# A change to a kernel

A Trainium2 kernel in Tile for eight cores. Each change is traced through the code before it is run; then its result is given, and at the end why.

## The inputs

From the reference program:

~~~python
D_MODEL = 1024
BATCH = 1
SEQ = 128
DEPTH = 2
DEC_BATCH = 1
DEC_SEQ = 512
PAST_LEN = 128
GRID_W = 64
HEAD_DIM = 64
N_HEADS = 8
N_KV_HEADS = 2
GROUP = N_HEADS // N_KV_HEADS
ATTN_W = N_HEADS * HEAD_DIM
KV_W = N_KV_HEADS * HEAD_DIM
WINDOW = 128
BLOCK = 128
HY_W = 512
FILT_EMB = 33
FILT_BANDS = (FILT_EMB - 1) // 2
FILT_HIDDEN = 64
D_FF = 2816
CONV_W = 3
ROPE_BASE = 10000.0
LN_EPS = 1e-5
DEEPNORM_ALPHA = (2 * DEPTH) ** 0.25
DEEPNORM_BETA = (8 * DEPTH) ** -0.25
IN_COLS = ATTN_W + 2 * KV_W + 3 * HY_W + 2 * D_MODEL
SPLITS = [ATTN_W, ATTN_W + KV_W, ATTN_W + 2 * KV_W, ATTN_W + 2 * KV_W + 3 * HY_W,
          ATTN_W + 2 * KV_W + 3 * HY_W + D_MODEL]
kernel_name = 'hybrid_dit_swa_hyena_deepnorm_step'
~~~

The reference program's inputs, by name, type and shape, before any split over the cores:

~~~text
x_prompt: bfloat16 [1, 128, 1024]
x_sample: bfloat16 [1, 512, 1024]
cache_k: bfloat16 [1, 2, 128, 2, 64]
cache_v: bfloat16 [1, 2, 128, 2, 64]
c: bfloat16 [1, 1024]
c_ctx: bfloat16 [1024]
w_ada: bfloat16 [2, 1024, 6144]
b_ada: bfloat16 [2, 6144]
w_in: bfloat16 [2, 1024, 4352]
attn_sink: bfloat16 [2, 8]
hy_conv_w: bfloat16 [2, 3, 1536]
hy_conv_b: bfloat16 [2, 1536]
filt_w1: bfloat16 [2, 33, 64]
filt_b1: bfloat16 [2, 64]
filt_freq1: bfloat16 [2, 64]
filt_w2: bfloat16 [2, 64, 64]
filt_b2: bfloat16 [2, 64]
filt_freq2: bfloat16 [2, 64]
filt_w3: bfloat16 [2, 64, 1024]
hy_bias: bfloat16 [2, 512]
w_pa: bfloat16 [2, 512, 1024]
w_pb: bfloat16 [2, 512, 1024]
w_out: bfloat16 [2, 1024, 1024]
ln1_g: bfloat16 [2, 1024]
ln1_b: bfloat16 [2, 1024]
w_up: bfloat16 [2, 1024, 5632]
ffn_conv_w: bfloat16 [2, 3, 2816]
ffn_conv_b: bfloat16 [2, 2816]
w_down: bfloat16 [2, 2816, 1024]
ln2_g: bfloat16 [2, 1024]
ln2_b: bfloat16 [2, 1024]
~~~

## The kernel

This version passes the check below. Parts that the changes do not touch are left out, as marked.

~~~python
import math
import numpy as np
import concourse.bass as bass
from concourse import mybir
BF = mybir.dt.bfloat16
F32 = mybir.dt.float32
I32 = mybir.dt.int32
AF = mybir.ActivationFunctionType
OP = mybir.AluOpType
AX = mybir.AxisListType
import ml_dtypes
BF_NP = ml_dtypes.bfloat16
# ... lines 13 to 35 left out
def _tables():
    t = {}
    t["ident"] = np.eye(128).astype(BF_NP)
    sel = np.zeros((4, 2, 128), np.float32)
    sel[2:4, 0] = 1.0
    sel[0, 1] = 1.0
    t["sel"] = sel.astype(BF_NP)
# ... lines 43 to 68 left out
    C, S = dft(512)
# ... lines 70 to 106 left out
UCH = [(0, 384), (384, 640)]
DCH = [(0, 383), (383, 640)]
# ... lines 109 to 113 left out
def kernel(tc, ins, outs):
# ... lines 115 to 118 left out
    mm_ = nc.tensor.matmul
    V = nc.vector
    S = nc.scalar
# ... lines 122 to 124 left out
    with es:
        P1 = es.enter_context(tc.sbuf_pool(name="p1", bufs=1))
        P2 = es.enter_context(tc.sbuf_pool(name="p2", bufs=2))
        PW = es.enter_context(tc.sbuf_pool(name="pw", bufs=1))
        PA = es.enter_context(tc.sbuf_pool(name="pa", bufs=2))
# ... lines 130 to 157 left out
        cst = {}
        def load_const(nm, shape, view, dt=BF):
            t = P1.tile(shape, dt, name="c_" + nm)
            dma(t[:], view)
            cst[nm] = t
# ... lines 163 to 174 left out
        def vrow(r, n, w0, w1, src):
            t, o = (vb1, 0) if r < 8 else (vb2, 8)
            dma(t[2 * (r - o):2 * (r - o) + 2 * n, w0:w1], src, nc.gpsimd)
# ... lines 178 to 214 left out
        def load_win_c(l, t, cols):
            src = ins["w_in"][l].rearrange("(k p) n -> p k n", p=128)
            for o, off in cols:
                dma(t[:, :, o:o + 64], src[:, :, bass.ds(off, 64)])
        def load_win_r(l, t):
            load_win_c(l, t, ((128, pid * 64 + 1280), (192, pid * 64 + 768), (0, kvh * 64 + 512), (64, pid * 64)))
        def load_win_b(l, t):
            src = ins["w_in"][l].rearrange("(k p) n -> p k n", p=128)
            dma(t[:, :, 384:512], src[:, :, bass.ds(pid * 128 + 2304, 128)])
            dma(t[:, :, 512:640], src[:, :, bass.ds(pid * 128 + 3328, 128)])
# ... lines 225 to 233 left out
        for j, nm in enumerate(("filt_b1", "filt_freq1", "filt_b2", "filt_freq2")):
# ... lines 235 to 237 left out
        V.tensor_tensor(out=cT[:, 2:4, :], in0=cF[:], in1=cT[:, 0:2, :], op=OP.subtract)
# ... lines 239 to 243 left out
        for c in (2, 8):
            V.tensor_scalar(out=vta[:, c:c + 2], in0=vta[:, c:c + 2], scalar1=1.0, scalar2=None, op0=OP.add)
        V.tensor_scalar(out=vta[:, 4:6], in0=vta[:, 4:6], scalar1=0.5, scalar2=None, op0=OP.mult)
# ... lines 247 to 265 left out
        def ada_chunk(l, s):
            ps = psum("sm")
            for k in range(8):
                mm_(ps[:, 0:2], ada_t[l, s][:, k, :], cT[:, 0:2, k], start=k == 0, stop=False)
                mm_(ps[:, 0:2], ada_t[l, s][:, k, :], cT[:, 2:4, k], start=False, stop=k == 7)
            b = vta[:, 2 * s + l:2 * s + l + 1]
            if s < 2 and l == 0:
                V.tensor_scalar(out=modv[l][:, s, :], in0=ps[:, 0:2], scalar1=b, scalar2=None, op0=OP.add)
            else:
                S.activation(modv[l][:, s, :], ps[:, 0:2], AF.Identity, scale=0.5 if s == 2 else 1.0, bias=b)
        ab = {}
        def affine(l, which_ln, lm, ssc, ssh):
# ... lines 278 to 281 left out
            for w in range(2):
                S.activation(t[:, 1, w:w + 1], modv[lm][:, ssc, w:w + 1], AF.Identity, scale=vcol(b, l), bias=modv[lm][:, ssh, w:w + 1])
# ... lines 284 to 291 left out
        def corr(l, which_ln, W, nc_, qs=(0, 1), late=None):
# ... lines 293 to 298 left out
            for q in qs:
                ps = psum("at")
                for k in range(8):
                    mm_(ps[0:40, :h], E[:, k, :], W[:, k, q * h:(q + 1) * h], start=k == 0, stop=k == 7)
# ... lines 303 to 307 left out
        def corr_mm(ps, p, key, o, c0, c1):
            sg = segs(c0, c1)
            for i, (s0, s1, w) in enumerate(sg):
                mm_(ps[0:p, s0 - c0:s1 - c0], crt[key][w][:, o:o + p], lnr["rw"][c0][:, s0 - c0:s1 - c0], start=False, stop=True, skip_group_check=True)
# ... lines 312 to 325 left out
        for c0, c1, w in segs(0, 383) + segs(383, 640):
            i = V.tensor_scalar(out=h_sb[:, c0:c1], in0=xp[:, c0:c1], scalar1=modv[0][:, 1, w:w + 1],
                                scalar2=modv[0][:, 0, w:w + 1], op0=OP.mult, op1=OP.add)
# ... lines 329 to 331 left out
        def pair(nm, ch):
            return [P1.tile([128, 8, c1 - c0], BF, name=f"{nm}{i}") for i, (c0, c1) in enumerate(ch)]
        e1 = [pair("e1a", [(0, 384), (383, 640)]), pair("e1b", DCH)]
        ex, e3, e4 = pair("e2", [(0, 384), (383, 640)]), pair("e3", UCH), pair("e4", UCH)
        e2 = [ex[0], ex[1][:, :, 0:256]]
        eu = [pair("e5", DCH), e1[0], ex]
# ... lines 338 to 341 left out
        def gather(dst, src, pattern="R p f -> S p R f", mode="repeat"):
            cc, sems = cc_box
            s = sems.pop(0)
            inc = cc.remote_dma_broadcast_einops(dst, src, remote_sem=s, **{mode: pattern})
# ... lines 346 to 371 left out
        def filt_mlp(l, a):
# ... lines 373 to 375 left out
            for h in range(2):
                if a == 0:
                    mm_(ps[h * 64:(h + 1) * 64, 0:384], w1f[:], cst["feats"][:, h * 384:(h + 1) * 384], start=True, stop=True)
                else:
                    mm_(ps[h * 64:(h + 1) * 64, 0:384], w2f[h * 64:(h + 1) * 64, :], h0[h * 64:(h + 1) * 64, :], start=True, stop=True)
            u = P2.tile([128, 384], F32, name="fu", tag="t1", bufs=3)
            V.tensor_scalar(out=u[:, :384], in0=ps[:, :384], scalar1=fq[:, 2 * a:2 * a + 1],
                            scalar2=fq[:, 2 * a + 1:2 * a + 2], op0=OP.mult, op1=OP.add)
            rn = P2.tile([128, 512], F32, name="frn", tag="t2", bufs=1)
            V.tensor_scalar(out=rn[:, :384], in0=u[:, :384], scalar1=M, scalar2=None, op0=OP.add)
            V.scalar_tensor_tensor(out=u[:, :384], in0=rn[:, :384], scalar=-M, in1=u[:, :384], op0=OP.add, op1=OP.subtract)
# ... lines 387 to 392 left out
            S.activation(h, u[:, :384], AF.Sin, scale=-2 * math.pi)
        def filt_w3(l):
# ... lines 395 to 399 left out
            for q in range(5):
                h, c = divmod(q * 128, 384)
                o = psB[:, c:c + 128] if h else psA[:, c:c + 128]
                mm_(o, h2[h * 64:(h + 1) * 64, c:c + 128], w3v[h * 64:(h + 1) * 64], start=True, stop=True)
            wv = cst["win"]
            V.tensor_tensor(out=hw[:, 0:3, :], in0=psA[:, 0:384].rearrange("p (a b) -> p a b", a=3), in1=wv[:, 0:3, :], op=OP.mult)
            V.tensor_tensor(out=hw[:, 3:5, :], in0=psB[:, 0:256].rearrange("p (a b) -> p a b", a=2), in1=wv[:, 3:5, :], op=OP.mult)
            for i in (0, 1):
                V.tensor_tensor(out=hw[0:1, i, 0:64], in0=hw[0:1, i, 0:64], in1=hyb[:, l, :], op=OP.add)
            hsd = P1.tile([128, 2, 5, 64], BF, name="fhsd", tag="fhsd")
            V.tensor_tensor(out=hsd[:, 0], in0=hw[:, :, 0:64], in1=hw[:, :, 64:128], op=OP.add)
            V.tensor_tensor(out=hsd[:, 1], in0=hw[:, :, 64:128], in1=hw[:, :, 0:64], op=OP.subtract)
            fst[l] = hsd
        def filt_dft(l):
            hsd = fst[l]
            ps = psum("mm")
            D = cst["dft"]
            for cs in range(2):
                for j in range(4):
                    o = cs * 256 + j * 64
                    for i in range(4):
                        mm_(ps[:, o:o + 64], D[:, cs, i, j * 128:(j + 1) * 128], hsd[:, cs, 1 + i, :], start=i == 0, stop=i == 3)
            g = P1.tile([128, 768], F32, name=f"GG{l}", tag="GG")
            S.copy(g[:, 0:512], ps[:])
            V.tensor_copy(g[:, 512:768], ps[:, 0:256])
            GG[l] = g
            ps = psum("mm")
            Dp = cst["dftp"]
            for cs in range(2):
                mm_(ps[:, cs * 64:cs * 64 + 64], Dp[:, cs, :], hsd[:, cs, 0, :], start=True, stop=True)
            g = P1.tile([128, 192], F32, name=f"GGp{l}", tag="GGp")
            V.tensor_copy(g[:, 0:128], ps[:, 0:128])
            V.tensor_copy(g[:, 128:192], ps[:, 0:64])
            GGp[l] = g
# ... lines 434 to 453 left out
        def load_up(l):
            t = PW.tile([128, 8, 704], BF, name="wup", tag="wup")
            src = ins["w_up"][l].rearrange("(k p) n -> p k n", p=128)
            dma(t[:, :, 0:352], src[:, :, bass.ds(pid * 352, 352)])
# ... lines 458 to 460 left out
        def load_up2(l, t):
            src = ins["w_up"][l].rearrange("(k p) n -> p k n", p=128)
            dma(t[:, :, 352:704], src[:, :, bass.ds(pid * 352 + 2816, 352)])
        def load_dn(l):
            t2 = PW.tile([128, 8, 3, 128], BF, name="wdn", tag="wdn")
            src = ins["w_down"][l].rearrange("(r q) n -> q r n", q=352)
            for i in range(3):
                p = 128 if i < 2 else 96
                dma(t2[0:p, :, i, :], src[i * 128:i * 128 + p])
# ... lines 470 to 478 left out
        def ln_stats(yf, parts, eslot):
# ... lines 480 to 482 left out
            for i, (t, sq, c0) in enumerate(tl):
                mm_(ps[:, i:i + 1], yf[:, t:t + 128], onesd[:], start=True, stop=True)
            for i, (t, sq, c0) in enumerate(tl):
                mm_(ps[:, m + i:m + i + 1], sq[:, t - c0:t - c0 + 128], onesd[:], start=True, stop=True)
# ... lines 487 to 489 left out
        lnr = {"rw": {}}
        def ln_chain(m, eslot, rows=True):
            sm = P2.tile([128, 10], F32, name="lsm", tag="lsm")
            marks["chain"] = V.tensor_reduce(out=sm[:, 0:2 * m], in_=eslot[:, :, 0:2 * m].rearrange("p r f -> p f r"), axis=AX.X, op=OP.add)
# ... lines 494 to 496 left out
            sc = P2.tile([128, 5, 4], BF, name="lsc", tag="lsc")
            V.scalar_tensor_tensor(out=sqm, in0=mu, scalar=-1.0, in1=mu, op0=OP.mult, op1=OP.mult)
            if rows:
                V.tensor_copy(sc[:, 0:m, 0], mu)
            V.tensor_tensor(out=ve, in0=sqm, in1=sm[:, m:2 * m], op=OP.add)
            V.tensor_scalar(out=ve, in0=ve, scalar1=0.0, scalar2=EPS, op0=OP.max, op1=OP.add)
            wi = P2.tile([128, 5], I32, name="lwi", tag="lwi")
            V.tensor_scalar(out=wi[:, 0:m], in0=ve.bitcast(I32), scalar1=1, scalar2=None, op0=OP.logical_shift_right)
            V.tensor_scalar(out=y0.bitcast(I32), in0=wi[:, 0:m], scalar1=-1.0, scalar2=float(0x5F3759DF), op0=OP.mult, op1=OP.add)
            V.tensor_tensor(out=q, in0=y0, in1=y0, op=OP.mult)
            V.tensor_scalar(out=ys, in0=y0, scalar1=0.375, scalar2=None, op0=OP.mult)
            V.tensor_tensor(out=w1, in0=q, in1=ve, op=OP.mult)
            V.scalar_tensor_tensor(out=q, in0=w1, scalar=-10.0 / 3.0, in1=w1, op0=OP.add, op1=OP.mult)
            V.scalar_tensor_tensor(out=r, in0=q, scalar=5.0, in1=ys, op0=OP.add, op1=OP.mult)
            if not rows:
                V.scalar_tensor_tensor(out=w[:, 5, 0:m], in0=mu, scalar=-1.0, in1=r, op0=OP.mult, op1=OP.mult)
                return w
            V.tensor_copy(sc[:, 0:m, 2], r)
            V.tensor_tensor(out=sc[:, 0:m, 1], in0=ve, in1=r, op=OP.mult)
            V.tensor_tensor(out=sc[:, 0:m, 3], in0=r, in1=sc[:, 0:m, 2], op=OP.subtract)
            return sc
        def ln_rows(sc, ranges):
            c0 = ranges[0][0]
            tl = lntiles(c0, ranges[-1][1])
            n = ranges[-1][1] - c0
            pt = psum("at", BF, 1024)
            for i, t in enumerate(tl):
                nc.tensor.transpose(pt[0:4, i * 128:(i + 1) * 128], sc[:, i, :], ident[:])
            rw = P2.tile([4, 640], BF, name="rw", tag="rw")
            m = len(tl)
            f = m if tl[-1] - c0 == (m - 1) * 128 else m - 1
            V.tensor_copy(rw[:, :f * 128], pt[0:4, :f * 128])
            if f < m:
                V.tensor_copy(rw[:, f * 128:n], pt[0:4, m * 128 - (n - f * 128):m * 128])
            return rw, c0, ranges
        def ln_rows2(t):
            rw, c0, ranges = t
            for r0, r1 in ranges:
# ... lines 535 to 545 stand in the diff
            return t1
        rbc = P1.tile([128, 640], F32, name="rbc")
        def scale_a(yf, c0, c1, abt, hdst):
            for s0, s1, w in segs(c0, c1):
                V.tensor_scalar(out=hdst[:, s0:s1], in0=yf[:, s0:s1], scalar1=abt[:, 0, w:w + 1], scalar2=None, op0=OP.mult)
        def prompt_view(t):
            return t
        layer_w = {}
# ... lines 554 to 572 stand in the diff
                corr_mm(ps, 128, (0, 2), j * 128, c0, c1)
            def ev(out, p0, p1, s0, s1, eng):
                if l:
                    V.tensor_tensor(out=out, in0=ps[p0:p1, s0 - c0:s1 - c0], in1=rbc[p0:p1, s0:s1], op=OP.mult)
                elif eng == 0:
                    S.copy(out, ps[p0:p1, s0 - c0:s1 - c0])
                else:
                    V.tensor_copy(out, ps[p0:p1, s0 - c0:s1 - c0])
            if j == 0:
                ev(B["kq"][:, c0:c1], 0, 128, c0, c1, 0)
                for s0, s1, w in segs(c0, c1):
                    if w == 1:
                        S.copy(B["q"][:, s0:s1], B["kq"][64:128, s0:s1])
                        continue
                    ns = s1 - s0
                    cos = cst["cos"][:, s0 - 128:s1 - 128]
                    if l:
                        cr = P2.tile([128, 260], F32, name="cr", tag="cr", bufs=1)
                        nc.gpsimd.tensor_tensor(out=cr[:, :ns], in0=cos, in1=rbc[:, s0:s1], op=OP.mult)
                        cos = cr[:, :ns]
                    pr = psum("at")
                    mm_(pr[:, :ns], cst["rot"][:], B["kq"][:, s0:s1], start=True, stop=True)
                    ta = P2.tile([128, 384], F32, name="ra", tag="t1", bufs=3)
                    V.tensor_tensor(out=ta[:, :ns], in0=ps[:, s0 - c0:s1 - c0], in1=cos, op=OP.mult)
                    tb = P2.tile([128, 512], F32, name="rb", tag="t2", bufs=1)
                    V.tensor_tensor(out=tb[:, :ns], in0=pr[:, :ns], in1=cst["sin"][:, s0 - 128:s1 - 128], op=OP.mult)
                    V.tensor_tensor(out=B["k"][:, s0:s1], in0=ta[0:64, :ns], in1=tb[0:64, :ns], op=OP.add)
                    nc.gpsimd.tensor_tensor(out=B["q"][:, s0:s1], in0=ta[64:128, :ns], in1=tb[64:128, :ns], op=OP.add)
            elif j == 1:
                for s0, s1, w in segs(c0, c1):
                    ev(zb1[:, zc(s0):zc(s1 - 1) + 1], 0, 128, s0, s1, 0)
            elif j == 2:
                for s0, s1, w in segs(c0, c1):
                    ev(zb2[:, zc(s0):zc(s1 - 1) + 1], 0, 64, s0, s1, 1)
                if l:
                    t = P2.tile([128, 384], F32, name="uvt", tag="t1", bufs=3)
                    S.copy(t[64:128, :n], ps[64:128, :n])
                    nc.gpsimd.tensor_tensor(out=B["uv"][64:128, c0:c1], in0=t[64:128, :n], in1=rbc[64:128, c0:c1], op=OP.mult)
                else:
                    ev(B["uv"][64:128, c0:c1], 64, 128, c0, c1, 0)
            else:
                src = ps[:, :n]
                if l:
                    t = P2.tile([128, 384], F32, name="gt", tag="t1", bufs=3)
# ... lines 617 to 623 stand in the diff
        cwt = [None, None]
        def conv_diags(l):
            t = P1.tile([128, 9, 128], BF, name="cw", tag="cw")
            for r in range(3):
                nc.gpsimd.tensor_scalar(out=t[:, r, :], in0=ident[:], scalar1=vcol(r, l), scalar2=None, op0=OP.mult)
                nc.gpsimd.tensor_scalar(out=t[0:64, 3 + r, 0:64], in0=ident[0:64, 0:64], scalar1=vcol(4 + r, l, 0, 64), scalar2=None, op0=OP.mult)
            cwt[l] = t
        def ffn_diags(l):
            t = P1.tile([128, 9, 128], BF, name="fcw", tag="cw")
            for i in range(3):
                p = 128 if i < 2 else 96
                for r in range(3):
                    nc.gpsimd.tensor_scalar(out=t[0:p, 3 * i + r, 0:p], in0=ident[0:p, 0:p], scalar1=vcol(8 + 3 * i + r, l, 0, p), scalar2=None, op0=OP.mult)
            cwt[l] = t
        def table(func):
            S.activation(dmy[:], onesdf[:], func)
        def conv(l, B, c0, c1):
            n = c1 - c0
            t = cwt[l]
            p1 = psum("mm")
            p2 = psum("mm")
            for s0, s1, w in segs(c0, c1):
                a = zc(s0)
                m = s1 - s0
                for r in range(3):
                    mm_(p1[:, s0 - c0:s1 - c0], t[:, r, :], zb1[:, a + r - 1:a + r - 1 + m], start=r == 0, stop=r == 2)
                for r in range(3):
                    mm_(p2[0:64, s0 - c0:s1 - c0], t[0:64, 3 + r, 0:64], zb2[:, a + r - 1:a + r - 1 + m], start=r == 0, stop=r == 2)
            S.activation(B["xx"][:, c0:c1], p1[:, :n], AF.Identity, bias=vcol(3, l))
            V.scalar_tensor_tensor(out=B["uv"][0:64, c0:c1], in0=p2[0:64, :n], scalar=vcol(7, l, 0, 64), in1=B["xx"][0:64, c0:c1],
                                   op0=OP.add, op1=OP.mult)
        def uv_trans(l, B, b0, b1):
            tp = psum("at", BF, 1024)
            m = b1 - b0
            for i in range(m):
                nc.tensor.transpose(tp[:, i * 128:(i + 1) * 128], B["uv"][:, (b0 + i) * 128:(b0 + i + 1) * 128], ident[:])
            V.tensor_copy(B["uvT"][:, b0:b1, :], tp[:, 0:m * 128].rearrange("p (a b) -> p a b", b=128))
        hst = {}
        def hy_dft(l, B, sample):
# ... lines 663 to 665 left out
            for cs in range(2):
                for j in range(nf):
                    o = cs * wd + j * 64
                    for i in range(nf):
                        lhs = cst["dft"][:, cs, i, j * 128:(j + 1) * 128] if sample else cst["dftp"][:, cs, :]
                        mm_(ps[:, o:o + 64], lhs, B["uvT"][:, (1 if sample else 0) + i, 0:64], start=i == 0, stop=i == nf - 1)
            hst[sample] = ps
        def hy_prod(l, B, sample):
# ... lines 674 to 681 left out
            (nc.gpsimd if sample else V).tensor_tensor(out=yf[:, 0, :wd], in0=p1[:, :wd], in1=p1[:, wd:2 * wd], op=OP.add)
# ... lines 683 to 685 left out
        def hy_idft_mm(l, B, sample):
# ... lines 687 to 690 left out
            for cs in range(2):
                for j in range(nf):
                    rhs = cst["idft"][:, cs, j, :] if sample else cst["dftp"][:, 2 + cs, :]
                    mm_(py[64:128, :n], yf[:, cs, j * 64:(j + 1) * 64], rhs, start=(cs == 0 and j == 0), stop=(cs == 1 and j == nf - 1))
# ... lines 695 to 699 left out
        def att_scores(l, B, bs):
            ckT, cv = layer_w[l]["ctx"]
            st = []
            for b in bs:
                ps = psum("mm")
                if b < 0:
                    nk = 1
                    mm_(ps[:, 0:128], B["q"][:, 0:128], B["kq"][0:64, 0:128], start=True, stop=True)
                    vs = [B["uvT"][:, 0, 64:128]]
                else:
# ... lines 710 to 712 left out
                    first = True
                    if b > 0:
                        mm_(ps[:, 128:256], ident[:], cst["mask"][:, 0:128], start=True, stop=False, skip_group_check=True)
                        first = False
                    if b < 3:
                        mm_(ps[:, (nk - 1) * 128:nk * 128], ident[:], cst["mask"][:, 128:256], start=first, stop=False, skip_group_check=True)
                    mm_(ps[:, 0:128], q, ckT[:], start=False, stop=False, skip_group_check=True)
                    mm_(ps[:, 128:nk * 128], q, B["k"][:, 128 + lo * 128:128 + hi * 128], start=False, stop=True, skip_group_check=True)
# ... lines 721 to 723 left out
        def att_soft(l, st):
            nb = len(st)
            sm = P2.tile([128, 6, 4], F32, name="asm", tag="asm", bufs=4)
            for i, (b, ps, w, vs, _) in enumerate(st):
                V.tensor_reduce(out=sm[:, 0, i:i + 1], in_=ps[:, :w], axis=AX.X, op=OP.max)
                V.tensor_scalar(out=sm[:, 1, i:i + 1], in0=sm[:, 0, i:i + 1], scalar1=-0.125, scalar2=sinkf[:, l:l + 1], op0=OP.mult, op1=OP.min)
            for i, (b, ps, w, vs, _) in enumerate(st):
# ... lines 731 to 735 left out
                S.activation(e[:, :w], ps[:, :w], AF.Exp, scale=0.125, bias=sm[:, 1, i:i + 1], accum_out=sm[:, 2, i:i + 1])
# ... lines 737 to 739 left out
        def att_norm(st, sm):
            nb = len(st)
            V.tensor_tensor(out=sm[:, 4, 0:nb], in0=sm[:, 2, 0:nb], in1=sm[:, 3, 0:nb], op=OP.add)
# ... lines 743 to 747 left out
        def att_pt(st, D, both=False):
            pts = []
            for i, (b, ps, w, vs, e) in enumerate(st):
                pt = psum("at")
                for t in range(w // 128):
                    mm_(pt[:, t * 128:(t + 1) * 128], e[:, t * 128:(t + 1) * 128], D[:, i, :], start=True, stop=True)
# ... lines 754 to 757 left out
                    V.tensor_copy(p[:, :w], pt[:, :w])
                pts.append(p)
            return pts
        def att_po(l, B, st, pts):
            po = psum("at")
            for i, (b, ps, w, vs, e) in enumerate(st):
                nk = w // 128
                for t in range(nk):
                    x = mm_(po[0:64, i * 128:(i + 1) * 128], vs[t], pts[i][:, t * 128:(t + 1) * 128], start=t == 0, stop=t == nk - 1)
            o = 128 + st[0][0] * 128
            V.tensor_copy(B["ah"][0:64, o:o + len(st) * 128], po[0:64, 0:len(st) * 128])
        def kv_prep(l, B):
            tp = psum("sm", BF, 1024)
            nc.tensor.transpose(tp[:, 0:64], B["kq"][0:64, 0:128], ident[0:64, 0:64])
            kvt = P2.tile([128, 128], BF, name="kvt", tag="kvt")
            V.tensor_copy(kvt[:, 0:64], tp[:, 0:64])
            V.tensor_copy(kvt[:, 64:128], B["uvT"][:, 0, 64:128])
            B["kvt"] = kvt
        def kv_out(l, B):
            gather(ekv[:], B["kvt"][:])
            for r in (0, 4):
                nc.sync.dma_start(out=outs[2][0, l, :, r // 4, :], in_=ekv[:, r, 0:64])
                nc.sync.dma_start(out=outs[3][0, l, :, r // 4, :], in_=ekv[:, r, 64:128])
        def proj(l, B, ci):
            c0, c1 = UCH[ci]
            n = c1 - c0
            wpab, wout = layer_w[l]["pab"]
            pa = psum("mm")
            pb = psum("mm")
            for r in range(8):
                i_ = mm_(pa[:, :n], wpab[0:64, r, :], e2[ci][0:64, r, :], start=r == 0, stop=r == 7)
                marks["proj", l, ci] = i_
                marks.setdefault(f"proj{l}", i_)
                mm_(pb[:, :n], wpab[64:128, r, :], e2[ci][64:128, r, :], start=r == 0, stop=r == 7)
            return pa, pb
        def proj_ev(l, B, ci, pa, pb):
            c0, c1 = UCH[ci]
# ... lines 795 to 802 stand in the diff
        def out_prep(l, B):
            ag = P1.tile([128, 2], F32, name=f"ag{l}")
            V.tensor_tensor(out=ag[:], in0=ab[l, 1][:, 0, :], in1=modv[l][:, 2, :], op=OP.mult)
            t = P1.tile([128, 384], F32, name="axa", tag="axa")
            for s0, s1, w in segs(0, 384):
                S.mul(t[:, s0:s1], B["ax"][:, s0:s1], ab[l, 1][:, 0, w:w + 1])
            axq[l] = ag, t
        def out_mm(l, B, ci):
            c0, c1 = UCH[ci]
            n = c1 - c0
            wpab, wout = layer_w[l]["pab"]
            po = psum("mm")
            for r in range(8):
                mm_(po[:, :n], wout[:, r, :], e3[ci][:, r, :], start=r == 0, stop=r == 7)
            if ci == 0:
                ag, t = axq[l]
                for s0, s1, w in segs(c0, c1):
                    V.scalar_tensor_tensor(out=B["h2"][:, s0:s1], in0=po[:, s0:s1], scalar=ag[:, w:w + 1],
                                           in1=t[:, s0:s1], op0=OP.mult, op1=OP.add)
                gather(e4[ci][:], B["h2"][:, c0:c1])
            for s0, s1, w in segs(c0, c1):
                V.scalar_tensor_tensor(out=B["ax"][:, s0:s1], in0=po[:, s0 - c0:s1 - c0], scalar=modv[l][:, 2, w:w + 1],
                                       in1=B["ax"][:, s0:s1], op0=OP.mult, op1=OP.add)
            return ln_sq(B["ax"], c0, c1, B["yb"], ci == 1), c0, c1
        def out_send(l, B, ci):
            c0, c1 = UCH[ci]
            scale_a(B["ax"], c0, c1, ab[l, 1], B["h2"])
            gather(e4[ci][:], B["h2"][:, c0:c1])
        def out_fin(l, B, ci):
            c0, c1 = UCH[ci]
            finq[ci] = ln_apply(B["ax"], c0, c1, nc.gpsimd)
        def out_fin2(l, B, ci):
            c0, c1 = UCH[ci]
            S.activation(B["ax2"][:, c0:c1], finq[ci][:, :c1 - c0], AF.Identity, scale=agb[:, 0 + l:1 + l], bias=agb[:, 2 + l:3 + l])
        finq = {}
        upp = {}
        def up_mm(l, B, ci, i, which=(0, 1)):
            c0, c1 = UCH[ci]
# ... lines 841 to 843 left out
            for w in which:
                ps = psum("mm")
                for k in range(8):
                    x = mm_(ps[0:p, :n], wup[:, k, w * 352 + i * 128:w * 352 + i * 128 + p], e4[ci][:, k, :], start=k == 0, stop=k == 7)
                    marks.setdefault(("up", l), x)
                upp[ci, i, w] = ps
        cvs = {}
        def up_e1(l, B, ci, i):
            c0, c1 = UCH[ci]
            d0, d1 = DCH[ci]
# ... lines 854 to 864 left out
        def up_e2(l, B, ci, i):
            d0, d1 = DCH[ci]
# ... lines 867 to 869 left out
            for s0, s1, w in segs(d0, d1):
                a = zc(s0)
                m = s1 - s0
                for r in range(3):
                    mm_(pc[0:p, s0 - d0:s1 - d0], t[0:p, 3 * i + r, 0:p], zg[i][0:p, a + r - 1:a + r - 1 + m], start=r == 0, stop=r == 2)
# ... lines 875 to 877 left out
        def up_e3(l, B, ci, i):
            d0, d1 = DCH[ci]
# ... lines 880 to 883 left out
        def down(l, B, ci, tiles):
            c0, c1 = DCH[ci]
# ... lines 886 to 890 left out
            for i in tiles:
                p = 128 if i < 2 else 96
                for r in range(8):
                    mm_(ps[:, :n], wdn[0:p, r, i, :], eu[i][ci][0:p, r, 0:n], start=(i == 0 and r == 0), stop=(i == 2 and r == 7))
        def post_mm(l, B, ci):
            c0, c1 = DCH[ci]
            ps = dnp[ci]
            for s0, s1, w in segs(c0, c1):
                V.scalar_tensor_tensor(out=B["ax2"][:, s0:s1], in0=ps[:, s0 - c0:s1 - c0], scalar=modv[l][:, 5, w:w + 1],
                                       in1=B["ax2"][:, s0:s1], op0=OP.mult, op1=OP.add)
# ... lines 901 to 905 left out
        def post_hn(l, B, ci):
            c0, c1 = DCH[ci]
            scale_a(B["ax2"], c0, c1, ab[l, 2], B["hn"])
            gather(e1[1][ci][:], B["hn"][:, c0:c1])
# ... lines 910 to 912 left out
        def post_fin(l, B, ci):
            c0, c1 = DCH[ci]
            finq[ci] = ln_apply(B["ax2"], c0, c1)
        def post_fin2(l, B, ci):
            c0, c1 = DCH[ci]
            n = c1 - c0
            t1 = finq[ci]
            S.activation(B["axn"][:, c0:c1], t1[:, :n], AF.Identity, scale=agb[:, 4 + l:5 + l], bias=agb[:, 6 + l:7 + l])
# ... lines 921 to 932 left out
        def fin_mm(B, ci):
            c0, c1 = DCH[ci]
            ps = dnp[ci]
            for s0, s1, w in segs(c0, c1):
                V.scalar_tensor_tensor(out=fin["yb"][:, s0:s1], in0=ps[:, s0 - c0:s1 - c0], scalar=modv[1][:, 5, w:w + 1],
                                       in1=B["ax2"][:, s0:s1], op0=OP.mult, op1=OP.add)
            S.activation(fin["sq"][:, c0:c1], fin["yb"][:, c0:c1], AF.Square)
            m = len(FT[ci])
            tp = psum("mm", BF, 1024)
            for i, q in enumerate(FT[ci]):
                nc.tensor.transpose(tp[:, i * 128:(i + 1) * 128], fin["yb"][:, q * 128:(q + 1) * 128], ident[:])
            ot = P2.tile([128, 4, 128], BF, name="ot", tag="ot", bufs=1)
            V.tensor_copy(ot[:, 0:m, :], tp[:, :m * 128].rearrange("p (a b) -> p a b", b=128))
            fin["ot"] = ot
        def fin_send(ci):
            gather(fin["eo"][ci], fin["ot"][:, 0:len(FT[ci]), :], "R p i d -> S p i R d")
        def fin_stats(ci):
            m = len(FT[ci])
            ps = psum("at")
            for i, q in enumerate(FT[ci]):
                mm_(ps[:, i:i + 1], fin["yb"][:, q * 128:(q + 1) * 128], onesd[:], start=True, stop=True)
                mm_(ps[:, m + i:m + i + 1], fin["sq"][:, q * 128:(q + 1) * 128], onesd[:], start=True, stop=True)
            st = P2.tile([128, 10], F32, name="st", tag="st")
            S.copy(st[:, 0:2 * m], ps[:, 0:2 * m])
            gather(est[1][ci][:, :, 0:2 * m], st[:, 0:2 * m])
        def fin_apply(ci, sc, i, aff, eng):
            t = fin["t"]
            q = FT[ci][i]
            o = fin["o"][:, q, :]
            y = fin["eo"][ci][:, i].rearrange("p r d -> p (r d)")
            if aff is S:
                S.activation(o, y, AF.Identity, scale=sc[:, 4, i:i + 1], bias=sc[:, 5, i:i + 1])
            else:
                V.tensor_scalar(out=o, in0=y, scalar1=sc[:, 4, i:i + 1], scalar2=sc[:, 5, i:i + 1], op0=OP.mult, op1=OP.add)
            eng.tensor_tensor(out=o, in0=o, in1=t[:, 0, :], op=OP.mult)
            eng.tensor_tensor(out=o, in0=o, in1=t[:, 1, :], op=OP.add)
        def fin_out(q):
            dst = outs[0][0] if q == 0 else outs[1][0, (q - 1) * 128:q * 128, :]
            nc.sync.dma_start(out=dst, in_=fin["o"][:, q, :])
        def bufs_for(l, ax_t):
            B = {}
            B["kq"] = P1.tile([128, 640], BF, name="kq", tag="kq")
            B["q"] = P1.tile([64, 640], BF, name="q", tag="q")
            B["k"] = P1.tile([64, 640], BF, name="k", tag="k")
# ... lines 977 to 983 stand in the diff
            B["h2"] = P2.tile([128, 640], BF, name="h2", tag="h")
            B["hn"] = P2.tile([128, 640], BF, name="hn", tag="h")
            B["u2"] = P1.tile([128, 3, 640], BF, name="u2", tag="u2")
            B["val"] = [P1.tile([128, 640], BF, name=f"val{i}", tag=f"val{i}") for i in range(3)]
            B["yb"] = P1.tile([128, 640], BF, name="yb", tag="uv")
            B["yb2"] = P1.tile([128, 640], BF, name="yb2", tag="xx")
            B["ax"] = ax_t
            B["ax2"] = P2.tile([128, 640], F32, name="ax2", tag="ax")
            if l == 0:
                B["axn"] = P2.tile([128, 640], F32, name="axn", tag="ax")
            return B
        def warm(n):
            ps = psum("at")
            for i in range(n):
                mm_(ps[:], ident[:], cst["dft"][:, 0, 0, :], start=True, stop=True)
        def front3(l, B, h, sp, gl=((0, 3), (0, 4), (1, 3), (1, 4))):
            gi = list(gl)
            gate = []
            def g_mm():
                a = gi.pop(0)
                ip_mm(l, a[0], a[1], B)
                gate.append(a)
            def g_ev():
                while gate:
                    a = gate.pop(0)
                    ip_ev(l, a[0], a[1], B)
            hy_dft(l, B, False)
            hy_dft(l, B, True)
            mp = att_soft(l, sp)
            s01 = att_scores(l, B, [0, 1])
            m01 = att_soft(l, s01)
            s23 = att_scores(l, B, [2, 3])
            dp = att_norm(sp, mp)
            pp = att_pt(sp, dp)
            hy_prod(l, B, False)
            g_mm()
            d01 = att_norm(s01, m01)
            p01 = att_pt(s01, d01, True)
            hy_prod(l, B, True)
            g_ev()
            m23 = att_soft(l, s23)
            att_po(l, B, sp, pp)
# ... lines 1026 to 1058 stand in the diff
            q0 = out_mm(l, B, 0)
            q1 = out_mm(l, B, 1)
            warm(3)
            ln_stats(B["yb"], [q0, q1], est[0][0])
            out_send(l, B, 1)
            run("a")
            warm(5 if l else 2)
            sc = ln_chain(5, est[0][0])
            table(AF.Gelu)
            up_mm(l, B, 0, 0)
            run("c")
            rw = ln_rows(sc, UCH)
            up_mm(l, B, 0, 1, (0,))
            ln_rows2(rw)
            run("k")
            up_mm(l, B, 0, 1, (1,))
            up_e1(l, B, 0, 0)
            up_mm(l, B, 0, 2, (0,))
            up_e1(l, B, 0, 1)
            up_e2(l, B, 0, 0)
            up_mm(l, B, 0, 2, (1,))
            up_e2(l, B, 0, 1)
            up_e1(l, B, 0, 2)
            up_e3(l, B, 0, 0)
            up_mm(l, B, 1, 0)
            up_e2(l, B, 0, 2)
            run("m")
            up_e3(l, B, 0, 1)
            up_e1(l, B, 1, 0)
            up_mm(l, B, 1, 1)
            up_e3(l, B, 0, 2)
            up_e2(l, B, 1, 0)
            up_e1(l, B, 1, 1)
            up_e3(l, B, 1, 0)
            out_fin(l, B, 0)
            out_fin(l, B, 1)
            up_mm(l, B, 1, 2)
# ... lines 1096 to 1118 left out
        with tc.collective(replica_groups=ALL, sems=24,
                           shared_outs=[t[:] for t in e1[0] + e1[1] + ex + e3 + e4 + eu[0] + [ekv]] + [t[:] for a in est for t in a] + [t[:] for t in eab.values()]) as cc:
            cc_box[0] = cc
            cc_box[1] = list(cc.sems)
            gather(e1[0][0][:, :, 0:383], h_sb[:, 0:383])
# ... lines 1124 to 1140 left out
            load_const("sel", [4, 2, 128], tabs["sel"][:, :, :])
# ... lines 1142 to 1150 left out
            B0 = bufs_for(0, ax)
            conv_diags(0)
            gather(e1[0][1][:], h_sb[:, 383:640])
# ... lines 1154 to 1156 left out
            ip(0, 0, 2, B0)
            ip(0, 0, 1, B0)
            filt_mlp(0, 1)
            ip(0, 1, 2, B0)
            filt_mlp(1, 1)
            ip(0, 1, 1, B0)
            conv(0, B0, 0, 382)
            conv(0, B0, 382, 640)
            filt_w3(0)
            table(AF.Exp)
            ip_mm(0, 0, 0, B0)
            ip_mm(0, 1, 0, B0)
            uv_trans(0, B0, 0, 5)
            layer_w[0] = {"ctx": ctx_fin(0, ctx0), "pab": pab0, "up": up0}
            ip_ev(0, 0, 0, B0)
            ip_ev(0, 1, 0, B0)
            sp0 = att_scores(0, B0, [-1])
            filt_dft(0)
            def f0c():
                vec_b()
                ada_chunk(0, 3)
                ada_chunk(0, 4)
                ada_chunk(0, 2)
            def f0c2():
                affine(0, 1, 0, 4, 3)
            def f0p():
                loads_after(marks["proj0"])
                load_up2(0, up0)
                filt_w3(1)
            r0 = front3(0, B0, {"c": f0c, "c2": f0c2}, sp0)
            def f0k():
                loads_after(marks["up", 0])
                load_ada(0, 5)
                load_ada(1, 1)
                layer_w[0]["dn"] = load_dn(0)
                load_ada(1, 0)
                win_t[1] = load_win_a(1)
                load_win_r(1, win_t[1])
                load_win_b(1, win_t[1])
                box.append(load_ctx(1))
                load_ada(1, 3)
                load_ada(1, 4)
            def f0a():
                ada_chunk(0, 5)
            def f0m():
                ada_chunk(1, 1)
                ada_chunk(1, 0)
                affine(0, 2, 1, 1, 0)
# ... lines 1205 to 1211 stand in the diff
            corr(0, 2, win_t[1], 640, (0,))
            post_st(0, B0)
            post_hn(0, B0, 1)
            late = []
            corr(0, 2, win_t[1], 640, (1,), late)
            sc = ln_chain(5, est[1][0])
            ip_mm(1, 0, 2, B1)
            rw = ln_rows(sc, DCH)
            for o, i_ in late:
                V.tensor_copy(o, i_)
            ip_mm(1, 0, 1, B1)
            ln_rows2(rw)
            loads_after(marks["chain"])
            layer_w[1] = {}
            layer_w[1]["pab"] = load_pab(1)
            load_ada(1, 2)
            layer_w[1]["up"] = load_up(1)
            layer_w[1]["dn"] = load_dn(1)
            ip_ev(1, 0, 2, B1)
            ip_ev(1, 0, 1, B1)
            ip_mm(1, 0, 0, B1)
            ip_mm(1, 1, 2, B1)
            ip_ev(1, 0, 0, B1)
            ip_mm(1, 1, 1, B1)
            conv(1, B1, 0, 382)
            ip_ev(1, 1, 2, B1)
            ip_ev(1, 1, 1, B1)
            ip_mm(1, 1, 0, B1)
            uv_trans(1, B1, 0, 2)
            layer_w[1]["ctx"] = ctx_fin(1, ctx1)
            conv(1, B1, 382, 640)
            ip_ev(1, 1, 0, B1)
            uv_trans(1, B1, 2, 5)
            sp1 = att_scores(1, B1, [-1])
            def f1c():
                ada_chunk(1, 3)
                ada_chunk(1, 4)
                ada_chunk(1, 2)
            def f1c2():
                affine(1, 1, 1, 4, 3)
            def f1p():
                post_fin(0, B0, 0)
                post_fin(0, B0, 1)
            def f1e():
                post_fin2(0, B0, 0)
                post_fin2(0, B0, 1)
            def f1k():
                ada_chunk(1, 5)
            def f1l():
                loads_after(marks["up", 1])
                load_ada(1, 5)
                fin_load()
        with tc.collective(replica_groups=ALL, sems=24,
                           shared_outs=[t[:] for t in e1[0] + ex + e3 + e4 + eu[0] + [ekv]] + [t[:] for a in est for t in a] + [eab[1, 1][:]]) as cc:
# ... lines 1266 to 1272 stand in the diff
            scA = ln_chain(2, est[1][0], rows=False)
            scB = ln_chain(3, est[1][1], rows=False)
            fin_apply(0, scA, 1, S, nc.gpsimd)
            fin_apply(0, scA, 0, S, V)
            fin_apply(1, scB, 0, V, V)
            fin_apply(1, scB, 1, S, V)
            fin_apply(1, scB, 2, S, V)
            for q in (0, 2, 3, 1, 4):
                fin_out(q)
~~~

## The check

Each version is built for the chip and then run in the instruction-level simulator with its race detector on. The run must end, and the outputs must be finite and agree with the reference within bounds. A version can fail by a data race, a semaphore race, a deadlock, NaN or inf, wrong values, a read of memory that it has not written, or a refusal by the build. The simulator fills memory that was never written with NaN and refuses most reads of bytes that still belong to an earlier tile. Tile gives a tile its slot at its first write; tiles of one tag take their slots in the order in which the code first writes them, while other ready work may be reordered; a deadlock over slots is found when the kernel is built.

## Change 1, to the kernel above

~~~diff
--- before.py
+++ after.py
@@ -535,11 +535,12 @@
                 pr = psum("at")
                 mm_(pr[:, :r1 - r0], cst["sel"][:, 0, :], rw[:, r0 - c0:r1 - c0], start=True, stop=True)
                 S.copy(rbc[:, r0:r1], pr[:, :r1 - r0])
-                lnr["rw"][r0] = rw[:, r0 - c0:r1 - c0]
+                lnr["rw"][r0] = rw[:, r0 - c0:]
+            lnr["rw"][384] = rw[:, 384 - c0:]
         def ln_apply(yf, c0, c1, eng=None):
             n = c1 - c0
             pm = psum("at")
-            mm_(pm[:, :n], cst["sel"][:, 1, :], lnr["rw"][c0], start=True, stop=True)
+            mm_(pm[:, :n], cst["sel"][:, 1, :], lnr["rw"][c0][:, :n], start=True, stop=True)
             t1 = P2.tile([128, 384], F32, name="t1", tag="t1", bufs=3)
             V.tensor_tensor(out=t1[:, :n], in0=yf[:, c0:c1], in1=pm[:, :n], op=OP.subtract)
             (eng or V).tensor_tensor(out=t1[:, :n], in0=t1[:, :n], in1=rbc[:, c0:c1], op=OP.mult)
@@ -554,19 +555,19 @@
         marks = {}
         ipp = {}
         def ip_mm(l, ci, j, B):
-            c0, c1 = DCH[ci]
-            n = c1 - c0
-            src = e1[l][ci]
+            c0, c1 = DCH[ci] if j < 3 else UCH[ci]
             W = win_t[l]
             ps = psum("mm")
-            for k in range(8):
-                i = mm_(ps[:, :n], W[:, k, j * 128:(j + 1) * 128], src[:, k, 0:n], start=k == 0, stop=k == 7)
-                marks.setdefault(("in", l), i)
-                if j == 3:
-                    marks.setdefault(("gate", l), i)
+            first = True
+            for t0, t1, a in ((c0, min(c1, 383), 0), (max(c0, 383), c1, 1)):
+                if t0 < t1:
+                    for k in range(8):
+                        mm_(ps[:, t0 - c0:t1 - c0], W[:, k, j * 128:(j + 1) * 128], e1[l][a][:, k, t0 - 383 * a:t1 - 383 * a],
+                            start=first, stop=k == 7, skip_group_check=True)
+                        first = False
             ipp[ci, j] = ps
         def ip_ev(l, ci, j, B):
-            c0, c1 = DCH[ci]
+            c0, c1 = DCH[ci] if j < 3 else UCH[ci]
             n = c1 - c0
             ps = ipp[ci, j]
             if l:
@@ -617,7 +618,7 @@
                     S.copy(t[:, :n], src)
                     src = t[:, :n]
                     nc.gpsimd.tensor_tensor(out=src, in0=src, in1=rbc[:, c0:c1], op=OP.mult)
-                S.activation(B["g"][:, j - 3, c0:c1], src, AF.Tanh, scale=0.5)
+                S.activation(B["g"][ci][:, j - 3, 0:n], src, AF.Tanh, scale=0.5)
         def ip(l, ci, j, B):
             ip_mm(l, ci, j, B)
             ip_ev(l, ci, j, B)
@@ -795,8 +796,9 @@
             n = c1 - c0
             ta = P2.tile([128, 384], F32, name="ma", tag="t1", bufs=3)
             tb = P2.tile([128, 512], F32, name="mb", tag="t2", bufs=1)
-            V.scalar_tensor_tensor(out=ta[:, :n], in0=B["g"][:, 0, c0:c1], scalar=1.0, in1=pa[:, :n], op0=OP.add, op1=OP.mult)
-            V.scalar_tensor_tensor(out=tb[:, :n], in0=B["g"][:, 1, c0:c1], scalar=1.0, in1=pb[:, :n], op0=OP.add, op1=OP.mult)
+            g = B["g"][ci]
+            V.scalar_tensor_tensor(out=ta[:, :n], in0=g[:, 0, :], scalar=1.0, in1=pa[:, :n], op0=OP.add, op1=OP.mult)
+            V.scalar_tensor_tensor(out=tb[:, :n], in0=g[:, 1, :], scalar=1.0, in1=pb[:, :n], op0=OP.add, op1=OP.mult)
             V.tensor_tensor(out=B["mg"][:, c0:c1], in0=ta[:, :n], in1=tb[:, :n], op=OP.add)
             gather(e3[ci][:], B["mg"][:, c0:c1])
         axq = {}
@@ -977,7 +979,7 @@
             B["uv"] = P1.tile([128, 640], BF, name="uv", tag="uv")
             B["uvT"] = P1.tile([128, 5, 128], BF, name="uvT", tag="uvT")
             B["xx"] = P1.tile([128, 640], BF, name="xx", tag="xx")
-            B["g"] = P1.tile([128, 2, 640], BF, name="g", tag="g")
+            B["g"] = [P1.tile([128, 2, c1 - c0], BF, name=f"g{i}", tag=f"g{i}") for i, (c0, c1) in enumerate(UCH)]
             B["ah"] = P1.tile([128, 640], BF, name="ah", tag="ah")
             B["mg"] = P1.tile([128, 640], BF, name="mg", tag="kq")
             B["fo"] = P1.tile([128, 640], BF, name="fo", tag="kq")
@@ -1026,33 +1028,33 @@
             att_po(l, B, s01, p01)
             hy_idft_mm(l, B, False)
             hy_idft_mm(l, B, True)
-            h["c"]()
+            g_mm()
             hy_out(l, B, 0, 128)
             hy_out(l, B, 128, 384)
             gather(e2[0][:], B["ah"][:, 0:384])
             hy_out(l, B, 384, 640)
             d23 = att_norm(s23, m23)
+            h["c"]()
             p23 = att_pt(s23, d23)
-            g_mm()
+            g_ev()
             att_po(l, B, s23, p23)
             gather(e2[1], B["ah"][:, 384:640])
             h["c2"]()
-            ffn_diags(l)
             def rest():
-                g_ev()
                 g_mm()
                 g_mm()
-                g_ev()
-            return rest
+            return rest, g_ev
         def back(l, B, h):
             run = lambda k: h[k]() if k in h else None
             kv_prep(l, B)
             pj = proj(l, B, 0)
-            h["g"]()
+            h["g"][0]()
             proj_ev(l, B, 0, *pj)
             pj = proj(l, B, 1)
+            h["g"][1]()
             proj_ev(l, B, 1, *pj)
             run("p")
+            ffn_diags(l)
             corr(l, 1, layer_w[l]["up"], 704)
             run("e")
             out_prep(l, B)
@@ -1205,7 +1207,7 @@
             def f0l():
                 conv_diags(1)
             box = []
-            back(0, B0, {"g": r0, "p": f0p, "k": f0a, "m": f0m, "c": f0k, "d": f0l, "a": lambda: filt_dft(1)})
+            back(0, B0, {"g": r0, "c2": f0c2, "p": f0p, "k": f0a, "m": f0m, "c": f0k, "d": f0l, "a": lambda: filt_dft(1)})
             ctx1 = box[0]
             B1 = bufs_for(1, B0["axn"])
             post_mm(0, B0, 1)
@@ -1266,7 +1268,7 @@
             cc_box[0] = cc
             cc_box[1] = list(cc.sems)
             r1 = front3(1, B1, {"c": f1c, "c2": f1c2}, sp1)
-            back(1, B1, {"g": r1, "p": f1p, "e": f1e, "c": f1l, "k": f1k})
+            back(1, B1, {"g": r1, "c2": f1c2, "p": f1p, "e": f1e, "c": f1l, "k": f1k})
             fin_mm(B1, 1)
             fin_stats(1)
             fin_send(1)
~~~

### Trace

1. Hunks in order.
 - `ln_rows2`: `lnr["rw"][r0]` becomes an open-ended slice, key 384 is added, and `ln_apply` cuts to `[:, :n]`.
 - `ip_mm`/`ip_ev`: for j of 3 or 4 the chunk comes from UCH. The matmuls run per source tile, and marks ("in", l) and ("gate", l) vanish.
 - The Tanh writes `B["g"][ci]`, and `proj_ev` reads it.
 - `bufs_for`: one g tile becomes g0 `[128,2,384]` and g1 `[128,2,256]`.
 - `front3`: the second `g_mm` moves up, `h["c"]` moves down, `g_ev` follows `att_pt`, and the return is a pair. `ffn_diags` moves to `back`.
 - `back`: `h["g"][0]` and `h["g"][1]` are called around the two projections.
 - The two dictionaries gain "c2".

2. Column coverage of `ip_mm`.
 - j=2, ci=0: (0,383). The first entry is t0=0, t1=383, a=0. The second is max(0,383)=383 against c1=383, so it is skipped.
 - j=2, ci=1: (383,640). The first entry has t0=383, t1=383 and is skipped. The second reads `e1[l][1][:, k, 0:257]`. Both equal the old reads.
 - j=3, ci=0: (0,384). The first reads `e1[l][0][:, k, 0:383]`. The second has t0=383, t1=384 and reads `e1[l][1][:, k, 0:1]` into PSUM column 383.
 - j=3, ci=1: (384,640). The first is skipped, and the second reads `[:, k, 1:257]` into columns 0:256.
 Widths are 384 and 257 for e1[0], and 383 and 257 for e1[1]. All slices fit.

3. Is any e1 column unwritten? `gather(e1[0][0][:, :, 0:383], h_sb[:, 0:383])` leaves column 383 of e1a unwritten, but the new code stops at 383 there and takes sequence column 383 from e1[0][1]. `gather(e1[0][1][:], h_sb[:, 383:640])` fills that tile. For layer 1, `gather(e1[1][ci][:], B["hn"][:, c0:c1])` uses DCH, so index 0 of tile 1 is column 383 as well.

4. Accumulation bits for j=3, ci=0. The k=0 matmul of segment one has `start=first` True, which clears the whole 2 KiB bank on all four quadrants, as the Trainium skill's PSUM page states. Columns 0:383 then accumulate over k=1..7. Segment two has `first` False. On column 383 the bit is clear, so k=0 overwrites and sets it, and k=1..7 add. A second start would have cleared the first segment's bits, but `first = False` is set inside the k loop after the very first matmul. The flag `stop=k == 7` occurs twice, and `skip_group_check=True` covers the re-opening. In layer 1 `corr_mm` adds with start=False to columns whose bits are all set.

5. Which rw does `corr_mm` read for the gates? With c0=0 and segments up to 384 it takes `lnr["rw"][0][:, s0:s1]`. The old slice held 383 columns, too short; the new one is `rw[:, 0:]`, 640 wide. With c0=384, DCH ranges alone would set only keys 0 and 383, and the added `lnr["rw"][384] = rw[:, 384 - c0:]`, c0 being 0, supplies the third. Without that line the key would still point at the UCH rw of layer 0.
 `ln_apply` with `[:, :n]` gives 384, 256, 383 or 257 columns, matching `pm[:, :n]`. All 640 columns of rw are written in `ln_rows`. The rw tag has two slots. Layer 1's gates and `post_fin` read the DCH rw before layer 1's own `ln_rows` in `back`, so the handle is live.

6. `rbc[:, 0:384]` in the layer 1 gate. `ln_rows2` writes 0:383 and 383:640, both before `front3`. The next writer is layer 1's `ln_rows2`, after the gates and `post_fin`. Closed.

7. g tiles. `B["g"][ci][:, j - 3, 0:n]` has n=384 for ci=0 and 256 for ci=1, equal to the tile width. `proj_ev` reads `g[:, 0, :]` against `pa[:, :n]` with the same UCH n. The bytes are 1536+1024=2560, the same as 2*640*2.
 The order of gates is (0,3), (0,4), (1,3), (1,4). The first is evicted by the first `g_ev` in `front3` and the second by the `g_ev` after `att_pt`. Hence g0 is whole before `proj_ev(l, B, 0, *pj)`. `h["g"][0]()` issues (1,3) and (1,4), and `h["g"][1]()` evicts both before `proj_ev(l, B, 1, *pj)`. No g half is read early.

8. Could the mm slots deadlock? The count behind `psum("mm")` is in lines left out. After `proj(0)` pa, pb and two gates are live: four. `proj_ev(0)` releases pa and pb, needing only g0. `proj(1)` then takes two, with the two gates still live: four again. The old order also held two projections and two gates inside `rest`, so the demand does not rise. In `front3` the second gate now lies after both `hy_prod` calls and after `att_soft` of s23 has read its scores; it holds one bank until `g_ev`, and the printed work between them uses "sm" and "at", apart from bodies that are left out whole or in part: `hy_out`, `vec_b`, `att_norm` and `att_pt`.
 Release of a gate needs only ScalarE and, in layer 1, a t1 slot and GpSimd. The t1 tag has three slots, and every user in this stretch is consumed before the next group. No cycle appears.

9. Cross-core reuse: `eu = [..., e1[0], ex]`, so `up_e3` for i=1 makes every core overwrite e1[0] on its peers. May a peer still be reading e1[0][1] for its late gates?
 A write into e1[0][0] needs the sender to hold every core's e4[0]. Each core sends that after `out_mm(0)` has read every core's e3[0], which is sent after `proj_ev(0)` has read g0. Gates (0,*) are then done, and they are the last readers of e1[0][0].
 A write into e1[0][1] is for chunk 1 and needs e4[1], which needs e3[1] from all, sent after g1 has been read. Gates (1,*) are then done. The moved `g_ev` removes g1 from the chunk 0 chain, but the chunk 0 write does not need it, since gates (1,*) read only e1[0][1]. In layer 1 the gates read e1[1], which nothing overwrites. Ordered.

10. `h["c"]` and `ffn_diags`. `f0c` runs `vec_b` and the modulation chunks 3, 4 and 2; `f0c2` needs 3 and 4 and still follows. `ffn_diags` reads `vcol(8 + ...)`, after that. It shares the bufs=1 tag "cw" with `conv_diags`; the conv matmuls precede it, and `up_e2`, the reader of `cwt[l]`, follows. `conv_diags(1)` comes from key "d", whose call is in lines left out, in the unchanged tail. Its output and `in0` are bf16 in SBUF on GpSimd, and its scalar comes from `vcol`, whose dtype is in lines left out; legal as before. The body of `hy_out` is left out; whether it uses a `vec_b` column cannot be seen.

11. Removed marks. No printed line reads ("in", l) or ("gate", l): the printed `loads_after` calls use "proj0", ("up", l) and "chain". Some helper bodies and the tail of `back` are left out, so a KeyError cannot be excluded wholly. Key "c2" in the dictionaries is read by no printed `run`; `front3` has its own. A second `affine` would in any case be issued through the same helper.

12. Weighing. No fault follows from the printed lines. The riskiest new access is the one-column matmul into PSUM column 383 from `e1[l][1][:, k, 0:1]`; `first = False` closes its accumulation, and the e3-to-e4 chain closes the remote reuse of its source. What remains is an unseen use of a removed mark or of a moved call's result. The forecast is that the version passes.

Verdict before the run: it passes the check (chance of passing: 83 in 100).

### Result

The version passed the check.

## Why change 1 passed

A near version read memory that it had not written, or went out of bounds:

~~~text
concourse.bass_interp.WorkerFailure: Worker process crashed during simulation: 1 (exit code 1), 2 (exit code 1), 3 (exit code 1), 4 (exit code 1), 6 (exit code 1), 7 (exit code 1), 8 (exit code 1)
Worker 1 raised RuntimeError: Attempt to read data for sbuf tensor g0_381 (id: 99) accessed memory that's partially uninitialized
(The other workers' errors are in this exception's `raised`, and on stderr.)
~~~

From that version to this one (the hunks that bear on the fault; 5 others are left out):

~~~diff
--- before.py
+++ after.py
@@ -555,17 +556,17 @@
         ipp = {}
         def ip_mm(l, ci, j, B):
-            c0, c1 = DCH[ci]
-            n = c1 - c0
-            src = e1[l][ci]
+            c0, c1 = DCH[ci] if j < 3 else UCH[ci]
             W = win_t[l]
             ps = psum("mm")
-            for k in range(8):
-                i = mm_(ps[:, :n], W[:, k, j * 128:(j + 1) * 128], src[:, k, 0:n], start=k == 0, stop=k == 7)
-                marks.setdefault(("in", l), i)
-                if j == 3:
-                    marks.setdefault(("gate", l), i)
+            first = True
+            for t0, t1, a in ((c0, min(c1, 383), 0), (max(c0, 383), c1, 1)):
+                if t0 < t1:
+                    for k in range(8):
+                        mm_(ps[:, t0 - c0:t1 - c0], W[:, k, j * 128:(j + 1) * 128], e1[l][a][:, k, t0 - 383 * a:t1 - 383 * a],
+                            start=first, stop=k == 7, skip_group_check=True)
+                        first = False
             ipp[ci, j] = ps
         def ip_ev(l, ci, j, B):
-            c0, c1 = DCH[ci]
+            c0, c1 = DCH[ci] if j < 3 else UCH[ci]
             n = c1 - c0
             ps = ipp[ci, j]
@@ -797,7 +798,6 @@
             tb = P2.tile([128, 512], F32, name="mb", tag="t2", bufs=1)
             g = B["g"][ci]
-            o = 0 if ci == 0 else 1
-            V.scalar_tensor_tensor(out=ta[:, :n], in0=g[:, 0, o:o + n], scalar=1.0, in1=pa[:, :n], op0=OP.add, op1=OP.mult)
-            V.scalar_tensor_tensor(out=tb[:, :n], in0=g[:, 1, o:o + n], scalar=1.0, in1=pb[:, :n], op0=OP.add, op1=OP.mult)
+            V.scalar_tensor_tensor(out=ta[:, :n], in0=g[:, 0, :], scalar=1.0, in1=pa[:, :n], op0=OP.add, op1=OP.mult)
+            V.scalar_tensor_tensor(out=tb[:, :n], in0=g[:, 1, :], scalar=1.0, in1=pb[:, :n], op0=OP.add, op1=OP.mult)
             V.tensor_tensor(out=B["mg"][:, c0:c1], in0=ta[:, :n], in1=tb[:, :n], op=OP.add)
             gather(e3[ci][:], B["mg"][:, c0:c1])
@@ -980,5 +980,5 @@
             B["uvT"] = P1.tile([128, 5, 128], BF, name="uvT", tag="uvT")
             B["xx"] = P1.tile([128, 640], BF, name="xx", tag="xx")
-            B["g"] = [P1.tile([128, 2, c1 - c0], BF, name=f"g{i}", tag=f"g{i}") for i, (c0, c1) in enumerate([(0, 384), (383, 640)])]
+            B["g"] = [P1.tile([128, 2, c1 - c0], BF, name=f"g{i}", tag=f"g{i}") for i, (c0, c1) in enumerate(UCH)]
             B["ah"] = P1.tile([128, 640], BF, name="ah", tag="ah")
             B["mg"] = P1.tile([128, 640], BF, name="mg", tag="kq")
~~~

The fragile place is column 383, where the gates' DCH layout (0:383, 383:640) meets the projection's UCH layout (0:384, 384:640).

In the near version `ip_ev` took `c0, c1 = DCH[ci]`, so for ci=0 n was 383. The Tanh line, `B["g"][ci][:, j - 3, 0:n]`, does not differ between the two, so it filled columns 0:383 of a g0 that was 384 wide. `proj_ev` then read `g[:, 0, o:o + n]` with o=0 and the UCH n of 384. Column 383 had never been written, which matches the message: tensor `g0_381`, "partially uninitialized". Its value lay in the first column of g1, which the read with o=1 skipped. The rule, that a VectorE read such as this one must cover only written bytes, comes from the stated check and this message.

The passing version chooses `DCH[ci] if j < 3 else UCH[ci]` in both `ip_mm` and `ip_ev` and sizes the tiles by UCH, so writer and reader both have 384 and 256 columns. Column 383 of the product comes from `e1[l][1][:, k, 0:1]`, not from the ungathered column 383 of e1[0][0]. `first = False` keeps that second segment from clearing the bank's bits; by the Trainium skill's PSUM page a clear bit makes the first write overwrite and later ones add.

On a chip. No chip run of this version is shown, and a pass in the simulator leaves that open.

The trace in hindsight. The forecast was right. Step 7 decided it, by matching the Tanh widths to the reads of g; steps 2 to 4 support it. Step 8 has a false claim. Step 8: "Release of a gate needs only ScalarE and, in layer 1, a t1 slot and GpSimd"; in layer 1 `ip_ev` first runs `corr_mm`, so TensorE matmuls are needed too. The recounted bank total of four stands. Step 8's mm supply, step 9's `up_e3` sends, step 10's scalar dtype behind `vcol` and its `hy_out` doubt, and step 11's marks rested on left-out lines. The pass settles the KeyError doubt, the `hy_out` doubt and the build's slot-deadlock doubt for this version.

To carry over. When an intermediate passes between two chunk splits that differ by one column, compare writer and reader widths for each chunk. If a product is split into segments within one PSUM bank, check that no segment's start clears the bits of columns that a later matmul, such as `corr_mm` in layer 1 here, still adds to.
